# A change to a kernel

A Trainium2 kernel in raw Bass. Each change is traced through the code before it is run; then its result is given, and at the end why.

## The inputs

From the reference program:

~~~python
D_MODEL = 1024
BATCH = 1
SEQ = 256
DEPTH = 1
HEAD_DIM = 64
RMS_EPS = 1e-6
NEG_INF = -1e30
ATTN_SCALE = HEAD_DIM ** -0.5
POOL_WIDTH = 512
POOL_GROUPS = 4
POOL_GROUP_DIM = POOL_WIDTH // POOL_GROUPS
POOL_WINDOWS = (2, 4, 8, 16)
SWA_Q_HEADS = 8
SWA_KV_HEADS = 2
SWA_GROUP = SWA_Q_HEADS // SWA_KV_HEADS
SWA_WINDOW = 128
SWA_BLOCK = 128
SWA_WIDTH = SWA_Q_HEADS * HEAD_DIM
SWA_KV_WIDTH = SWA_KV_HEADS * HEAD_DIM
MOBA_HEADS = 8
MOBA_BLOCK = 256
MOBA_TOPK = 3
MOBA_Q_CHUNK = 64
MOBA_WIDTH = MOBA_HEADS * HEAD_DIM
N_BRANCH = 3
IN_SIZES = (POOL_WIDTH, POOL_WIDTH,
            SWA_WIDTH, SWA_KV_WIDTH, SWA_KV_WIDTH, SWA_WIDTH,
            MOBA_WIDTH, MOBA_WIDTH, MOBA_WIDTH, MOBA_WIDTH,
            N_BRANCH * D_MODEL)
IN_WIDTH = sum(IN_SIZES)
DEPTH_2 = 2
CHUNK = 64
LEFT_CHUNKS = 8
BAND_CHUNKS = LEFT_CHUNKS + 1
BAND = BAND_CHUNKS * CHUNK
MIX_WIDTH = D_MODEL
RWKV_WIDTH = MIX_WIDTH // 2
ATT_WIDTH = MIX_WIDTH - RWKV_WIDTH
DECAY_LORA = 64
def setup_inputs(seed=0):
    out = dict(first_inputs(seed))
    for name, value in second_inputs(seed + 1).items():
        if name != "x":
            out[name + "_2"] = value
    return out
def setup_inputs(seed=0):
    import zlib
    import numpy as np
    out = dict(_drawn_inputs(seed))
    spreads = {}
    factors = {'sink_logits': 8.0,
     'l0_a0_2': 3.565,
     'l0_k_k_2': 4.249,
     'l0_lnx_b_2': 6.618,
     'l1_pw1_b_2': 6.966,
     'l1_dw_b_2': 3.564,
     'l1_ln_b_2': 7.48,
     'l1_pw2_b_2': 4.721}
    for name, (base, spread) in spreads.items():
        noise = np.random.default_rng([zlib.crc32(name.encode()), seed]).standard_normal(out[name].shape)
        drawn = base * np.exp(spread * noise) if base else spread * noise
        out[name] = __import__('jax').numpy.asarray(drawn.astype(out[name].dtype))
    for name, factor in factors.items():
        out[name] = (out[name] * factor).astype(out[name].dtype)
    return out
~~~

## The kernel

This version passes the check below. Parts that the changes do not touch are left out, as marked.

~~~python
from contextlib import ExitStack
import math
import numpy as np
import concourse.bass as bass
from concourse import mybir
F32 = mybir.dt.float32
F32R = mybir.dt.float32r
ALU = mybir.AluOpType
ACT = mybir.ActivationFunctionType
AX_X = mybir.AxisListType.X
P = 128
T = 256
NT = T // P
DM = 1024
KC = DM // P
HD = 64
NEG = -1e30
SCALE = HD ** -0.5
UNIT = 2048
RAWS, WBUFS = 4, 3
C = 32
NCH = T // C
# ... lines 23 to 27 left out
UCOLS = 288
# ... lines 29 to 34 left out
def shape_constants():
    names, parts, at = {}, [], 0
    def put(name, a):
        nonlocal at
        a = np.asarray(a, np.float32)
        names[name] = (at, at + a.shape[1])
        parts.append(a)
        at += a.shape[1]
# ... lines 43 to 46 left out
    put("head_ones", (i // HD) == (j // HD))
# ... lines 48 to 51 left out
    r, c = i % C, np.arange(C)[None, :]
# ... lines 53 to 56 left out
    put("upinc32", ((i // C) == (j // C)) & (i <= j))
    keep = at
# ... lines 59 to 63 left out
    for p in range(4):
        put(f"unfold{p}", ((i == 32 * p) & (j < HD)) | ((i == 32 * p + 16) & (j >= HD)))
    put("scan_keep", np.tile((np.arange(T) % C != 0).astype(np.float32), (P, 4)))
    return names, keep, np.ascontiguousarray(np.concatenate(parts, 1))
CONST, NKEEP, CONSTS = shape_constants()
# ... lines 69 to 80 left out
class Plan:
    def __init__(self):
        self.units, self.uses, self.count, self.done = [], {}, [0] * 8, {}
        self.turn = 0
    def use(self, name, bank=None):
        if bank is None:
            bank = self.turn
            self.turn ^= 1
        assert name not in self.uses
        self.uses[name] = (bank, self.count[bank])
# ... lines 91 to 95 left out
def plan():
# ... lines 97 to 108 left out
        for b, bank in enumerate(banks):
# ... lines 110 to 153 left out
    for n, i in enumerate(RW_ORDER):
# ... lines 155 to 157 left out
        elif n == 1:
# ... lines 159 to 161 left out
        elif n == 3:
            s.use("kn", 6)
        elif n == 5:
# ... lines 165 to 180 left out
        for tt in range(NT):
# ... lines 182 to 184 left out
    for c in range(NCH):
        s.use(f"sae{c}", 2), s.use(f"sao{c}", 3)
        if c < NCH - 1:
            s.use(f"st{c}", 1)
# ... lines 189 to 193 left out
        elif c == 4:
# ... lines 195 to 242 left out
def build(nc, A, consts_d, ext_d, out_d):
    PL = plan()
    UNITS = PL.units
    NU = len(UNITS)
    UID = {u: n for n, u in enumerate(UNITS)}
    PARTIAL = [n for n in range(NU) if PL.done[n] is None]
# ... lines 249 to 255 left out
    with ctx:
# ... lines 257 to 286 left out
        banks = ctx.enter_context(nc.psum_tensor("banks", [P, 8, 512], F32))
# ... lines 288 to 291 left out
        at = CONST["mask_swa"][0]
        unfold = cst[:, at:at + 4 * P]
# ... lines 294 to 350 left out
        Bn, Kn, Vn = tiles(slot(3)), tiles(slot(10)), tiles(slot(11))
# ... lines 352 to 359 left out
        def S(c):
            if c == 0:
                return thb[:, 1, 0:T]
            place = extra_t if c < 4 else over[:, 2048:3072].rearrange("p (i n) -> p i n", i=2)
            return place[:, (c % 4) // 2, (c % 2) * 256:(c % 2) * 256 + 256]
        SA = tiles(slot(4))
# ... lines 366 to 376 left out
        def shifted(i):
            at = 5120 + (i % 3) * 8 * UCOLS
            return arena[:, at:at + 8 * UCOLS].rearrange("p (j q t) -> p j q t", j=2, q=4)
# ... lines 380 to 383 left out
        def bank(name):
            return banks[:, PL.uses[name][0], :]
        def wait_full(eng, name):
            b, n = PL.uses[name]
            eng.wait_ge(filled[b], n + 1)
        def wait_empty(eng, name):
            b, n = PL.uses[name]
            eng.wait_ge(emptied[b], n + 1)
        def full(name):
            return filled[PL.uses[name][0]]
        def empty(name):
            return emptied[PL.uses[name][0]]
        def wait_unit_used(eng, u):
            if PL.done[u] is None:
                eng.wait_ge(E("unit_summed"), PARTIAL.index(u) + 1)
            else:
                wait_full(eng, PL.done[u])
        def head_views(a):
            kind, h = divmod(a, 8)
            hp, pair = HD * (h % 2), h // 2
            q = (bq, cq, q2)[kind][hp:hp + HD, pair, :]
            if kind == 0:
                return q, bk[hp:hp + HD, pair // 2, :], bv[:, :, HD * (h // 4):HD * (h // 4) + HD]
            return q, (ck, k2)[kind - 1][hp:hp + HD, pair, :], (cv, v2)[kind - 1][:, :, HD * h:HD * h + HD]
        def exps_done(a):
            return 3 * min(a + 1, 8) + 2 * max(0, a - 7)
        def block_cols(tt, h):
            return slice(T * tt + C * (4 * (h % 2) + h // 2), T * tt + C * (4 * (h % 2) + h // 2) + C)
# ... lines 412 to 415 left out
        def grid(tile, at, *dims):
            return bass.AP(tensor=tile.tensor, offset=tile.offset + at, ap=[list(tile.ap[0])] + [list(d) for d in dims])
        def by_halves(tile):
            return tile.rearrange("p (h b j) -> p j h b", b=2, j=16)
        def by_chunk(ap):
            return ap.rearrange("p (c t) -> p c t", t=C)
        pcb = pcs[:, :].rearrange("p (c o) -> p c o", o=1).broadcast_to([P, 32, C])
# ... lines 423 to 428 left out
        def _(sp):
# ... lines 430 to 432 left out
            for n in range(NU):
# ... lines 434 to 436 left out
                rows, cols = {"TH": (512, 512), "N": (512, 512), "D": (256, 1024)}.get(kind, (1024, 256))
                if n >= RAWS:
                    sp.wait_ge(E("lo_split"), n - RAWS + 1)
                sp.dma_start(raw[:, n % RAWS, :].rearrange("p (j n) -> p j n", n=cols),
                             mat(w)[r:r + rows, c:c + cols].rearrange("(j p) n -> p j n", p=P))\
# ... lines 442 to 555 left out
        def _(act):
# ... lines 557 to 580 left out
            def squares(residual=None, gain=False, order=None):
                if order:
                    pass
                elif residual is None or residual.startswith("dn"):
# ... lines 585 to 587 left out
                for t, c in order:
                    if residual is None:
# ... lines 590 to 595 left out
                    if gain:
                        act.wait_ge(E("gained"), 2 * c + t + 1)
                        h = slice(t * DM + c * 512, t * DM + c * 512 + 512)
# ... lines 599 to 692 left out
            for g in range(2):
                r = slice(g * HD, (g + 1) * HD)
# ... lines 695 to 697 left out
            for g in range(2):
                act.dma_start(bk[(1 - g) * HD:(2 - g) * HD, g, :], bk[g * HD:(g + 1) * HD, g, :])\
# ... lines 700 to 702 left out
            def step():
                s = next(heads, None)
                if s is None:
# ... lines 706 to 745 left out
            for n, u in enumerate(RW_ORDER):
# ... lines 747 to 757 left out
                elif n == 1:
# ... lines 759 to 771 left out
                elif n == 2:
# ... lines 773 to 777 left out
                elif n == 3:
                    wait_full(act, "kn")
                    nc.scalar.activation(rk[:, 0:T], bank("kn")[:, 0:T], ACT.Sqrt).then_inc(empty("kn"), 1)
                elif n == 5:
# ... lines 782 to 785 left out
                    nc.scalar.activation(pcs[:, :], Lc[:, C - 1::C], ACT.Exp).then_inc(E("decay_exps"), 1)
# ... lines 787 to 791 left out
            transposed_out("vn", Vn)
# ... lines 793 to 798 left out
            transposed_out("kn", Kn)
            next_unit()
            transposed_out("bn", Bn)
# ... lines 802 to 838 left out
            def half(t):
                return slice(t * P, (t + 1) * P)
# ... lines 841 to 843 left out
            def group_deviation(t):
                wait_full(act, f"gv{t}")
                nc.scalar.activation(group_sd[:, half(t)], bank(f"gv{t}")[:, 0:P], ACT.Sqrt, scale=1.0 / HD, bias=EPSG)\
# ... lines 847 to 853 left out
                act.wait_ge(E("rwkv_out"), t + 1)
                nc.scalar.activation(yh[:, 0:4, half(t)], centred[:, :, half(t)], ACT.Copy).then_inc(E("rwkv_hi"), 1)
            rwkv_high(0)
            group_deviation(1)
            rwkv_high(1)
            for _ in range(2):
                next_unit()
            def ffn(tag, k0, residual):
                split_norm(tag)
                squares(residual)
                for i in range(FF_STEPS + 1):
                    if i < FF_STEPS:
                        next_unit()
                        k = k0 + i
                        for t in range(2):
                            wait_full(act, f"up{tag}_{i}_{t}")
                            nc.scalar.activation(thb[:, k % 2, t * T:(t + 1) * T], bank(f"up{tag}_{i}_{t}")[:, T:2 * T], ACT.Copy)\
                                .then_inc(E("hidden_low_rows"), 1)
                        act.wait_ge(E("hidden_squared"), k + 1)
                        if i >= 3:
                            wait_unit_used(act, UID[("D", DOWN[tag], 256 * (i - 3), 0)])
                        nc.scalar.activation(yh[:, 2 * (i % 3):2 * (i % 3) + 2, :], chunks(ytmp[:, k % 2, :]), ACT.Copy)\
                            .then_inc(E("hidden_hi"), 1)
                    if i >= 1:
                        next_unit()
            ffn("f0", 0, "wp")
            squares("dnf0", order=((0, 0), (1, 0)))
            split_norm("n4", (0, 1))
            squares("dnf0", order=((0, 1), (1, 1)))
            split_norm("n4", (2, 3))
            def taps_out(i):
                wait_full(act, f"taps{i}")
                for j in range(2):
                    c = 2 * i + j
                    nc.scalar.activation(acc[:, c, :], bank(f"taps{i}")[:, j * T:(j + 1) * T], ACT.Identity, scale=0.5,
                                         bias=vcol("l1_dw_b_2", c)).then_inc(empty(f"taps{i}") if j else E("convolved"), 1)
            for i in range(4):
                next_unit()
                if i == 3:
                    taps_out(0)
                for tag, dst, fn, scale, bias in (("pa", ytmp, ACT.Identity, 1.0, lambda c: vcol("l1_pw1_b_2", c)),
                                                  ("pb", thb, ACT.Tanh, 0.5, lambda c: hb[:, c:c + 1])):
                    if tag == "pb":
                        next_unit()
                    wait_empty(act, f"{tag}{i}")
                    for j in range(2):
                        h = dst[:, 0, j * T:(j + 1) * T]
                        nc.scalar.activation(h, h, fn, scale=scale, bias=bias(2 * i + j)).then_inc(E("glu_parts"), 1)
            next_unit()
            taps_out(1)
            wait_full(act, "lnc")
            nc.scalar.activation(ln_shift, bank("lnc")[:, 0:T], ACT.Copy, scale=2.0 / DM).then_inc(empty("lnc"), 1)
            mark(nc.scalar.activation(NMAX[:, 0:1], EPSL, ACT.Sqrt))
            def ln_square(first, n):
                nc.scalar.activation(lnsq[:, first:first + n, :], acc[:, first:first + n, :], ACT.Square)\
                    .then_inc(E("ln_squares"), 1)
            for k in range(2):
                act.wait_ge(E("ln_centred"), k + 1)
                ln_square(2 * k, 2)
            wait_empty(act, "taps2")
            ln_square(4, 2)
            wait_empty(act, "taps3")
            ln_square(6, 1)
            wait_empty(act, "taps3b")
            ln_square(7, 1)
            wait_full(act, "lnm")
            nc.scalar.activation(ln_mean_sq, bank("lnm")[:, 0:T], ACT.Square, scale=1.0 / DM).then_inc(E("ln_mean_sq"), 1)
            nc.scalar.activation(ln_rest, bank("lnm")[:, 0:T], ACT.Copy, scale=1.0 / DM).then_inc(empty("lnm"), 1)
            wait_empty(act, "lnv")
            nc.scalar.activation(lnsd, lnsd, ACT.Sqrt, bias=EPSL).then_inc(E("ln_deviation"), 1)
            def ln_tanh(c):
                act.wait_ge(E("ln_divided"), c // 2 + 1)
                nc.scalar.activation(lnsq[:, c, :], acc[:, c, :], ACT.Tanh, scale=hln[:, c:c + 1],
                                     bias=hln[:, 8 + c:9 + c]).then_inc(E("ln_tanh"), 1)
            def ln_affine(c):
                act.wait_ge(E("ln_tanh"), c + 1)
                nc.scalar.activation(acc[:, c, :], acc[:, c, :], ACT.Identity, scale=vcol("l1_ln_w_2", c),
                                     bias=vcol("l1_ln_b_2", c)).then_inc(E("ln_affine"), 1)
            def ln_hi(n, first, count):
                act.wait_ge(E("ln_silu"), n + 1)
                nc.scalar.activation(xh[:, first:first + count, :], lnsq[:, first:first + count, :], ACT.Copy, scale=0.5)\
                    .then_inc(E("ln_hi"), 1)
            ln_tanh(0), ln_tanh(1), ln_tanh(2)
            ln_hi(0, 0, 1), ln_hi(1, 1, 1)
            ln_tanh(3), ln_affine(2), ln_affine(3)
            ln_hi(2, 2, 2)
            ln_tanh(4), ln_tanh(5), ln_affine(4), ln_affine(5)
# ... lines 941 to 968 left out
        def _(dve):
# ... lines 970 to 989 left out
            def next_unit_half(i):
                u, h = unit[0] + 2, slice(i * UNIT // 2, (i + 1) * UNIT // 2)
# ... lines 992 to 1062 left out
            def scores(a):
# ... lines 1064 to 1068 left out
                elif 2 <= a < 18:
# ... lines 1070 to 1118 left out
            def heads_step(s, base, n):
# ... lines 1120 to 1122 left out
                elif s > 1:
# ... lines 1124 to 1272 left out
            for n, u in enumerate(RW_ORDER):
# ... lines 1274 to 1292 left out
                elif n == 2:
# ... lines 1294 to 1302 left out
                elif n == 3:
# ... lines 1304 to 1309 left out
                elif n == 5:
                    for i in range(2):
                        h = slice(512 * i, 512 * i + 512)
# ... lines 1313 to 1315 left out
            def masked(dst, use, par):
                m = const("up32").rearrange("p (a b j) -> p a b j", a=1, b=1).broadcast_to([P, NT, 4, C])
                wait_full(dve, use)
                nc.vector.tensor_tensor(
                    dst.rearrange("p (s e h j) -> p s e h j", s=NT, e=2, j=C)[:, :, par, :, :],
                    bank(use)[:, 0:T].rearrange("p (s h j) -> p s h j", s=NT, j=C), m, ALU.mult).then_inc(empty(use), 1)
# ... lines 1322 to 1401 left out
            nc.vector.memset(S(0), 0.0).then_inc(E("state_zeroed"), 1)
# ... lines 1403 to 1415 left out
            scores(20), scores(21)
            solved("Z1", 1)
            corner = const("corner").rearrange("p (b j) -> p b j", b=1).broadcast_to([P, 16, C])
            wait_full(dve, "EX")
            dve.wait_ge(E("r_scaled"), 1)
            nc.vector.tensor_tensor(by_chunk(EX), by_chunk(bank("EX")), corner, ALU.mult).then_inc(empty("EX"), 1)
            probabilities(20), probabilities(21)
            answers_out(18)
            solved("ZZ", 0)
            scores(22), scores(23)
            solved("ZZ", 1)
            probabilities(22), probabilities(23)
            answers_out(20)
            decayed = thb[:, 0, 0:T]
            def heads_of(ap):
                return ap.rearrange("p (h d) -> p h d", d=HD)
            for c in range(NCH):
                tt, pb = c // 4, 32 * (c % 4)
                if c < NCH - 1:
                    pc1 = pcs[:, c::NCH].rearrange("p (c o) -> p c o", o=1).broadcast_to([P, 4, HD])
                    if c:
                        wait_empty(dve, f"st{c - 1}")
                    mark(nc.vector.tensor_tensor(heads_of(decayed), heads_of(S(c)), pc1, ALU.mult))
                for par in range(2):
                    use = f"sa{'eo'[par]}{c}"
                    wait_full(dve, use)
                    nc.vector.tensor_tensor(heads_of(SA[pb:pb + C, tt, :])[:, par::2, :], heads_of(bank(use)[pb:pb + C, 0:T]),
                                            Z[pb:pb + C, 1, tt, par::2, :], ALU.add).then_inc(empty(use), 1)
                upto = const("upinc32").rearrange("p (o t) -> p o t", o=1).broadcast_to([P, 2, P])
                for par in range(2):
                    use = f"pr{'eo'[par]}{c}"
                    wait_full(dve, use)
                    at = 512 * (c // 2 % 2) + T * (c % 2)
                    nc.vector.tensor_tensor(products(2 * tt + par)[:, at:at + T].rearrange("p (h t) -> p h t", h=2),
                                            bank(use)[:, 0:T].rearrange("p (h t) -> p h t", h=2), upto, ALU.mult)\
                        .then_inc(empty(use), 1)
                if c < NCH - 1:
                    wait_full(dve, f"st{c}")
                    sync()
                    nc.vector.tensor_tensor(S(c + 1), bank(f"st{c}")[:, 0:T], decayed, ALU.add).then_inc(empty(f"st{c}"), 1)
                if c < 2:
                    next_unit_half(c)
                if c == 1:
                    answers_out(22)
                elif c == 2:
                    dve.wait_ge(E("bonus_shifted"), 4)
                    nc.vector.tensor_tensor(bonus, bonus, gT, ALU.mult).then_inc(E("bonus_gated"), 1)
            def half(ap, t):
                return chunks(ap)[:, :, t * P:(t + 1) * P]
            def centre(t):
                wait_full(dve, f"gm{t}")
                wait_empty(dve, f"y{t}")
                nc.vector.scalar_tensor_tensor(out=centred[:, :, t * P:(t + 1) * P], in0=bank(f"gm{t}").rearrange("p (c t) -> p c t", c=4),
                                               scalar=-1.0 / HD, in1=half(LD, t), op0=ALU.mult, op1=ALU.add)\
                    .then_inc(empty(f"gm{t}"), 1)
            def group_rstd(t):
                wait_empty(dve, f"gv{t}")
                sd = group_sd[:, t * P:(t + 1) * P]
                nc.vector.reciprocal(sd, sd).then_inc(E("group_rstd"), 1)
            def normalize(t):
                wait_full(dve, f"gv_b{t}")
                y = centred[:, :, t * P:(t + 1) * P]
                wait_empty(dve, f"gm{t}")
                nc.vector.tensor_tensor(y, y, bank(f"gv_b{t}").rearrange("p (c t) -> p c t", c=4), ALU.mult)\
                    .then_inc(empty(f"gv_b{t}"), 1)
            def gate_and_shift(t):
                y = centred[:, :, t * P:(t + 1) * P]
                wait_empty(dve, f"gv_b{t}")
                mark(nc.vector.tensor_tensor(y, y, half(gT, t), ALU.mult))
                sync()
                nc.vector.tensor_tensor(y, y, half(bonus, t), ALU.add).then_inc(E("rwkv_out"), 1)
            def rwkv_low(t):
                dve.wait_ge(E("rwkv_hi"), t + 1)
                r = slice(t * P, (t + 1) * P)
                nc.vector.tensor_tensor(yl[:, 0:4, r], centred[:, :, r], yh[:, 0:4, r].bitcast(F32), ALU.subtract)\
                    .then_inc(E("rwkv_lo"), 1)
            centre(0)
            next_unit()
# ... lines 1494 to 1514 left out
            def ffn(tag, k0):
                for i in range(FF_STEPS + 1):
                    if i < FF_STEPS:
# ... lines 1518 to 1520 left out
                        for t in range(2):
                            name = f"up{tag}_{i}_{t}"
                            dve.wait_ge(E("hidden_low_rows"), 2 * k + t + 1)
                            cols = slice(t * T, (t + 1) * T)
# ... lines 1525 to 1546 left out
            next_unit_half(0)
            ffn_add("f0", 1, 0), ffn_add("f0", 0, 1)
            next_unit_half(1)
            split_norm("n4", (0, 1))
            ffn_add("f0", 1, 1)
            dve.wait_ge(E("squares_summed"), summed[0] + 4)
            for t in range(NT):
                mean_squares(t).then_inc(E("mean_square"), 1)
            summed[0] += 4
            split_norm("n4", (2, 3))
            for t in range(NT):
                nc.vector.tensor_scalar(row_diag[:, t * P:(t + 1) * P], ident, rstd_of(t), None, ALU.mult)\
                    .then_inc(E("row_diag"), 1)
            dve.wait_ge(E("pad_zeroed"), 16)
            def glu(i):
                dve.wait_ge(E("glu_parts"), 4 * i + 4)
                nc.vector.scalar_tensor_tensor(out=upad[:, 2 * i:2 * i + 2, PAD:PAD + T], in0=chunks(thb[:, 0, 0:512]),
                                               scalar=1.0, in1=chunks(ytmp[:, 0, :]), op0=ALU.add, op1=ALU.mult)\
                    .then_inc(E("glu"), 1)
            def build_taps(i):
                if i >= 2:
                    wait_full(dve, f"taps{i - 2}")
                weights = dwt[:, :].rearrange("p (g b o) -> p g b o", g=TAP_GROUPS, o=1)[:, :, 8 * i:8 * i + 8, :]
                eye = const("eye32").rearrange("p (a b m) -> p a b m", a=1, b=1)
                nc.vector.tensor_tensor(tap_blocks(i), eye.broadcast_to([P, TAP_GROUPS, 8, 32]),
                                        weights.broadcast_to([P, TAP_GROUPS, 8, 32]), ALU.mult)\
                    .then_inc(E("taps_built"), 1)
            for i in range(4):
                next_unit()
                if i == 0:
                    wait_full(dve, "rb4")
                    nc.vector.tensor_copy(row_tile, bank("rb4")[:, 0:T]).then_inc(empty("rb4"), 1)
                    wait_empty(dve, "rb4")
                else:
                    dve.wait_ge(E("glu"), i)
                scaled_out(chunks(ytmp[:, 0, :]), f"pa{i}")
                next_unit()
                scaled_out(chunks(thb[:, 0, 0:512]), f"pb{i}")
                glu(i)
                if i < 3:
                    build_taps(i)
            next_unit()
            def on_pairs(col):
                return col.rearrange("p (o t) -> p o t", o=1).broadcast_to([P, 2, T])
            def pair(k):
                return acc[:, 2 * k:2 * k + 2, :]
            def two_halves(ap):
                mark(nc.vector.tensor_tensor(ap[:, 0:T], ap[:, 0:T], ap[:, T:2 * T], ALU.add))
            wait_empty(dve, "taps0"), wait_empty(dve, "taps1")
            wait_full(dve, "taps1")
            mark(nc.vector.tensor_tensor(chunks(ln_sums), pair(0), pair(1), ALU.add))
            sync()
            nc.vector.tensor_tensor(ln_sums[:, 0:T], ln_sums[:, 0:T], ln_sums[:, T:2 * T], ALU.add).then_inc(E("ln_early_sum"), 1)
            build_taps(3)
            wait_empty(dve, "lnc")
            for k in range(2):
                nc.vector.tensor_tensor(pair(k), pair(k), on_pairs(ln_shift), ALU.subtract).then_inc(E("ln_centred"), 1)
            for c in range(4):
                ins = nc.vector.tensor_scalar(ln_late[:, c, :], ln_shift, vcol("l1_dw_b_2", 4 + c), None, ALU.subtract)
                mark(ins)
            dve.wait_ge(E("pw2b_loaded"), 16)
            for s in range(NT):
                mark(nc.vector.tensor_tensor(xn[:, s, :], xn[:, s, :], pw2b, ALU.add))
            sync()
            def late_out(use, first, n):
                wait_full(dve, use)
                nc.vector.scalar_tensor_tensor(out=acc[:, first:first + n, :], in0=chunks(bank(use)[:, 0:n * T]), scalar=0.5,
                                               in1=ln_late[:, first - 4:first - 4 + n, :], op0=ALU.mult, op1=ALU.subtract)\
                    .then_inc(empty(use), 1)
            late_out("taps2", 4, 2)
            wait_empty(dve, "taps2")
            nc.vector.tensor_tensor(ln_sums[:, T:2 * T], acc[:, 4, :], acc[:, 5, :], ALU.add).then_inc(E("ln_late_sum"), 1)
            sq_sums = lnsq[:, 0:2, :]
            for k in (1, 2):
                dve.wait_ge(E("ln_squares"), k + 1)
                if k == 2:
                    sync()
                mark(nc.vector.tensor_tensor(sq_sums, sq_sums, lnsq[:, 2 * k:2 * k + 2, :], ALU.add))
            sync()
            nc.vector.tensor_tensor(ln_sq_sums, lnsq[:, 0, :], lnsq[:, 1, :], ALU.add).then_inc(E("ln_square_sum"), 1)
# ... lines 1627 to 1690 left out
            def end_add(n):
                name, cols = f"end{n}", slice(512 + T * n, 512 + T * n + T)
# ... lines 1693 to 1719 left out
        def _(pe):
            mm = nc.tensor.matmul
            seen = [0] * 8
            unit = [0]
            def take(name):
                b, n = PL.uses[name]
                assert n == seen[b], name
                seen[b] += 1
# ... lines 1728 to 1730 left out
            def give(ins, name):
                ins.then_inc(full(name), 1)
            def wait_chunk(source, k):
                if source == "merged":
                    pe.wait_ge(E("merged_lo"), k + 1)
                elif source == "ln":
                    pe.wait_ge(E("ln_lo"), (1, 2, 3, 3, 4, 4, 5, 5)[k])
                elif source:
# ... lines 1739 to 1751 left out
            def t_unit(name, source=None, halves=False, between=None):
# ... lines 1753 to 1759 left out
                for t, k in order:
# ... lines 1761 to 1764 left out
                    c = slice(t * P, (t + 1) * P)
# ... lines 1766 to 1768 left out
            def wide_unit(name, source=None, between=None):
# ... lines 1770 to 1776 left out
                for t, k in order:
# ... lines 1778 to 1781 left out
                    c = slice(t * P, (t + 1) * P)
# ... lines 1783 to 1786 left out
            def th_unit(names, chunk):
# ... lines 1788 to 1790 left out
                for t in range(4):
                    if t % 2 == 0:
                        out = take(names[t // 2])
                    for k in range(4):
                        c = slice(t * P, (t + 1) * P)
# ... lines 1796 to 1799 left out
            def nat_unit(names, half, ah=xh, al=xl, source=None, turn=None, part=None):
                turn = half if turn is None else turn
# ... lines 1802 to 1807 left out
                order = [(s, k) for s in (range(NT) if part is None else (part,)) for k in range(4)]
                if source == "ln":
                    order = [(s, k) for k in range(4) for s in range(NT)]
                for s, k in order:
                    if k == 0 and not turn:
                        take(names[s])
                    c, rows = 4 * half + k, slice(s * P, (s + 1) * P)
                    if s == 0:
                        wait_chunk(source, c)
                    ins = three(bank(names[s]), ah[:, c, rows], al[:, c, rows], h[:, k, :], l[:, k, :],
# ... lines 1818 to 1822 left out
            def first_units(names, half):
# ... lines 1824 to 1828 left out
                for term, (left, right) in enumerate(((xh, h), (xh, l), (xl, h))):
                    if term == 1:
                        pe.wait_ge(E("lo_split"), u + 1)
                    for k in range(4):
# ... lines 1833 to 1835 left out
                        elif term == 2:
                            wait_chunk("n0", c)
                        for s in range(NT):
                            ins = mm(outs[s], left[:, c, s * P:(s + 1) * P], right[:, k, :], start=(half, term, k) == (0, 0, 0),
# ... lines 1840 to 1865 left out
            def row_transposes(tag, residual, c):
                for q in (2 * c, 2 * c + 1):
                    out = take(f"{tag}_t{q}")
                    for s in range(NT):
# ... lines 1870 to 1873 left out
                        rows = gained[:, s * DM:(s + 1) * DM] if tag == "n2" else xn[:, s, :]
                        for i in range(2):
                            k = 2 * q + i
                            ins = nc.tensor.transpose(out[:, i * T + s * P:i * T + s * P + P], rows[:, k * P:k * P + P], ident)
# ... lines 1878 to 1902 left out
            def answered_pair(first):
# ... lines 1904 to 1907 left out
                for r in range(2):
                    for par in range(2):
                        o = out[HD * par:HD * par + HD, 0:T]
# ... lines 1911 to 1960 left out
            def step():
                s = next(heads, None)
                if s is not None:
# ... lines 1964 to 2022 left out
            for n, u in enumerate(RW_ORDER):
# ... lines 2024 to 2030 left out
                elif n == 1:
                    pe.wait_ge(E("lora_loaded"), 48)
                    pe.wait_ge(E("xw_tanh"), 1)
                    for i in range(2):
                        outs = [take(f"z{i}"), take(f"a{i}")]
                        for j in range(2):
                            c = 2 * i + j
                            last = [mm(out[:, j * T:(j + 1) * T], lora[rows, m, c * P:(c + 1) * P], xwa[rows, :],
                                       start=True, stop=True)
                                    for out, rows, m in ((outs[0], slice(0, 64), 0), (outs[1], slice(64, 128), 1))]
# ... lines 2041 to 2048 left out
                elif n == 3:
                    pe.wait_ge(E("kk_squares"), 1)
                    head_rows("kn", rk)
                elif n == 5:
# ... lines 2053 to 2055 left out
            def htile(ap, tt, h):
                hp = HD * (h % 2)
                return ap[hp:hp + HD, (h // 2) * T + tt * P:(h // 2) * T + tt * P + P]
# ... lines 2059 to 2064 left out
            def chunk_rows(i):
                return slice(C * i, C * i + C)
            def gram(name, left, right):
                outs = [take(f"{name}{par}") for par in range(2)]
                for p in range(4):
                    for tt in range(NT):
                        cols = slice(tt * P + C * p, tt * P + C * p + C)
                        last = [mm(outs[par][chunk_rows(i), cols], htile(left, tt, 2 * p + par)[:, chunk_rows(i)],
                                   htile(right, tt, 2 * p + par)[:, chunk_rows(i)], start=True, stop=True)
# ... lines 2074 to 2076 left out
            def cross_products():
                out = take("EX")
                for h in range(16):
                    cols = slice(C * h, C * h + C)
# ... lines 2081 to 2084 left out
            def values_first(tt):
                out = take(f"AV{tt}")
                for h in range(8):
                    for i in range(4):
                        r = chunk_rows(i)
                        ins = mm(out[r, h * HD:(h + 1) * HD], AK[r, block_cols(tt, h)], Vn[r, tt, h * HD:(h + 1) * HD],
                                 start=True, stop=True)
                give(ins, f"AV{tt}")
            def solve(name, tt, left):
                for n in range(2):
                    out = take(f"{name}{tt}_{n}")
                    for h in range(4 * n, 4 * n + 4):
                        for i in range(4):
                            r = chunk_rows(i)
                            ins = mm(out[r, (h % 4) * P:(h % 4 + 1) * P].rearrange("p (w d) -> p w d", w=2),
                                     left[r, block_cols(tt, h)], Z[r, :, tt, h, :], start=name == "Z1" and h % 4 == 0,
                                     stop=True, skip_group_check=True)
# ... lines 2102 to 2162 left out
            def attention_part(c, s, ks):
# ... lines 2164 to 2168 left out
                rows = slice(s * P, (s + 1) * P)
                for k in ks:
                    ins = three(out, yh[:, 4 + k, rows], yl[:, 4 + k, rows], h[:, k, :], l[:, k, :], k == 0, False)
                if s == 1 and ks[-1] == 3:
                    ins.then_inc(E("unit_summed"), 1)
            def rwkv_part(c, s, ks=range(4)):
                u = UID[("N", "l0_w_out_2", 0, 512 * c)]
                if s == 0 and ks[0] == 0:
                    arrived(u)
                if c == 0:
                    pe.wait_ge(E("rwkv_lo"), s + 1)
                h, l = w_views(u, 512)
                rows = slice(s * P, (s + 1) * P)
                for k in ks:
                    ins = three(bank(f"wp{c}_{s}"), yh[:, k, rows], yl[:, k, rows], h[:, k, :], l[:, k, :], False, k == 3)
                if ks[-1] == 3:
                    give(ins, f"wp{c}_{s}")
            def both_parities(one, n=4):
                for p in range(n):
                    last = [one(p, par) for par in range(2)]
                return last
            def state_part(tt, j0, j1, start):
                for j in range(j0, j1):
                    c = 4 * tt + j
                    def answered(p, par):
                        hp = HD * par
                        return mm(bank(f"y{tt}")[hp:hp + HD, p * P + j * C:p * P + (j + 1) * C],
                                  S(c)[hp:hp + HD, p * HD:(p + 1) * HD], rTil[hp:hp + HD, p * T + c * C:p * T + (c + 1) * C],
                                  start=start and j == 0 and p == 0, stop=False)
                    both_parities(answered)
            def product_part(tt, left, off, stop):
                def answered(p, par):
                    h, hp = 2 * p + par, HD * par
                    return mm(bank(f"y{tt}")[hp:hp + HD, p * P:(p + 1) * P], left[:, tt, h * HD:(h + 1) * HD],
                              products(2 * tt + par)[:, off + p * P:off + (p + 1) * P], start=False, stop=stop and p == 3)
                return both_parities(answered)[1]
            def first_half_outputs(c):
                if c == 4:
                    take("y0")
                    state_part(0, 0, 4, True)
                elif c == 5:
                    product_part(0, SA, 0, False)
                else:
                    give(product_part(0, Vn, 512, True), "y0")
            for c in range(NCH):
                tt, pb = c // 4, 32 * (c % 4)
                rows = slice(pb, pb + C)
                def state_mm(left, right, start):
                    def one(p, par):
                        h = 2 * p + par
                        hc = slice(h * HD, (h + 1) * HD)
                        return mm(bank(f"st{c}")[HD * par:HD * par + HD, p * HD:(p + 1) * HD],
                                  left[rows, tt, hc], right[rows, tt, hc], start=start and p == 0, stop=not start and p == 3)
                    return one
                def recalled(p, par):
                    hp = HD * par
                    return mm(outs[par][rows, p * HD:(p + 1) * HD], WT[tt][hp:hp + HD, p, pb:pb + C],
                              S(c)[hp:hp + HD, p * HD:(p + 1) * HD], start=True, stop=True)
                def received(p, par):
                    h = 4 * (c % 2) + 2 * p + par
                    return mm(outs[par][:, p * P:(p + 1) * P], htile(kTil if c // 2 % 2 else bTil, tt, h), htile(rTil, tt, h),
                              start=True, stop=True)
                if c:
                    wait_empty(pe, f"st{c - 1}")
                if c == 4:
                    wait_empty(pe, "wt1")
                outs = [take(f"sa{e}{c}") for e in "eo"]
                for par, ins in enumerate(both_parities(recalled)):
                    give(ins, f"sa{'eo'[par]}{c}")
                if c < NCH - 1:
                    take(f"st{c}")
                    both_parities(state_mm(Kn, Vn, True))
                outs = [take(f"pr{e}{c}") for e in "eo"]
                for par, ins in enumerate(both_parities(received, 2)):
                    give(ins, f"pr{'eo'[par]}{c}")
                if c == 1:
                    answered_pair(22)
                if c == 0:
                    turned(22)
                    for n in range(2):
                        wait_empty(pe, f"ZZ1_{n}")
                    states_transposed(1)
                if c < NCH - 1:
                    wait_empty(pe, f"sae{c}"), wait_empty(pe, f"sao{c}")
                    give(both_parities(state_mm(Bn, SA, False))[1], f"st{c}")
                if c < 3:
                    wait_empty(pe, f"o{9 + c}")
                if c < 4:
                    for s, ks in (((0, (0, 1)),), ((0, (2,)),), ((0, (3,)), (1, (0,))), ((1, (1, 2, 3)),))[c]:
                        attention_part(0, s, ks)
                elif c < NCH - 1:
                    first_half_outputs(c)
            def group_mean(t):
                wait_empty(pe, f"y{t}")
                give(mm(take(f"gm{t}").rearrange("p (c t) -> p c t", c=4), head_ones, YT[:, :, t * P:(t + 1) * P],
                        start=True, stop=True), f"gm{t}")
            def group_variance(t):
                pe.wait_ge(E("gn_squares"), t + 1)
                out = take(f"gv{t}")
                for p in range(4):
                    ins = mm(out[32 * p:32 * p + 32, 0:P], head_ones[:, 48:80], ysq[:, p, t * P:(t + 1) * P], start=True, stop=True)
                give(ins, f"gv{t}")
            def unfold_group(t):
                pe.wait_ge(E("group_rstd"), t + 1)
                out = take(f"gv_b{t}")
                for p in range(4):
                    ins = mm(out[:, p * P:(p + 1) * P], unfold[:, p * P:(p + 1) * P], group_sd[:, t * P:(t + 1) * P],
                             start=True, stop=True)
                give(ins, f"gv_b{t}")
            group_mean(0)
            take("y1")
            state_part(1, 0, 4, True)
            wait_empty(pe, f"sae{NCH - 1}"), wait_empty(pe, f"sao{NCH - 1}")
            product_part(1, SA, 0, False)
            wait_empty(pe, f"pre{NCH - 1}"), wait_empty(pe, f"pro{NCH - 1}")
            give(product_part(1, Vn, 512, True), "y1")
            group_variance(0)
            attention_part(1, 0, range(4))
            unfold_group(0)
            group_mean(1)
            attention_part(1, 1, range(4))
            group_variance(1)
            rwkv_part(0, 0, range(2))
# ... lines 2292 to 2298 left out
            def ffn(tag, k0):
                def down(u, j, quarters):
# ... lines 2301 to 2303 left out
                    for s, c in quarters:
                        b, name, rs = 4 + 2 * s + c, f"dn{tag}_{2 * s + c}", slice(s * P, (s + 1) * P)
                        if j == 0:
                            pe.wait_ge(emptied[b], PL.uses[name][1])
                            seen[b] += 1
                        last = FF_STEPS - 2 if (tag, s, c) == ("f1", 1, 1) else FF_STEPS - 1
                        for k in range(2):
                            cs = slice(512 * c, 512 * c + 512)
# ... lines 2312 to 2316 left out
                def narrow_end(u, j):
                    h, l = w_views(u, DM)
                    buf, rs = 2 * (j % 3), slice(P, 2 * P)
                    for n in range(2):
                        out, cs = take(f"end{n}")[:, 0:T], slice(512 + T * n, 512 + T * n + T)
# ... lines 2322 to 2325 left out
                for i in range(FF_STEPS + 1):
# ... lines 2327 to 2330 left out
                        continue
                    u, j = unit[0], i - 1
                    arrived(u)
                    if j < FF_STEPS - 2 or (tag == "f0" and j == FF_STEPS - 2):
                        down(u, j, rows_first).then_inc(E("unit_summed"), 1)
                    elif tag == "f0":
                        down(u, j, columns_first[:3])
                        row_transposes("n4", "dnf0", 0)
                        down(u, j, columns_first[3:])
                    elif j == FF_STEPS - 2:
                        down(u, j, rows_first[:3])
                    else:
                        down(u, j, rows_first[:2])
                        down(u - 1, j - 1, rows_first[3:])
                        down(u, j, rows_first[2:3])
                        narrow_end(u, j)
            ffn("f0", 0)
            def conv_taps(i):
                pe.wait_ge(E("taps_built"), i + 1)
                pe.wait_ge(E(f"rows_shifted{i % 3}"), 256 * (i // 3 + 1))
                for j in range(2):
                    conv_half(i, j, f"taps{i}", not j, j)
            def conv_half(i, j, use, first, last):
                out = take(use) if first else bank(use)
                cols = slice(0, T) if first else slice(T, 2 * T)
                for g in range(TAP_GROUPS):
                    for q in range(4):
                        ins = mm(out[32 * q:32 * q + 32, cols], tap_blocks(i)[:, g, 4 * j + q, :],
                                 shifted(i)[:, j, q, SHIFTS * g:SHIFTS * g + T], start=g == 0, stop=g == TAP_GROUPS - 1)
                if last:
                    give(ins, use)
            for i in range(4):
                if i == 0:
                    t_unit("pa0", "n4", halves=True, between=lambda: row_transposes("n4", "dnf0", 1))
                    pe.wait_ge(E("row_diag"), 2 * NT)
                    give(mm(take("rb4")[:, 0:T], const("ones"), row_diag, start=True, stop=True), "rb4")
                else:
                    t_unit(f"pa{i}")
                t_unit(f"pb{i}")
                if i == 2:
                    conv_taps(0)
            conv_taps(1)
            ones = const("ones")
            pe.wait_ge(E("taps_built"), 3)
            pe.wait_ge(E("rows_shifted2"), 256)
            conv_half(2, 0, "taps2", True, False)
            pe.wait_ge(E("ln_early_sum"), 1)
            give(mm(take("lnc")[:, 0:T], ones, ln_sums[:, 0:T], start=True, stop=True), "lnc")
            conv_half(2, 1, "taps2", False, True)
            pe.wait_ge(E("taps_built"), 4)
            pe.wait_ge(E("rows_shifted0"), 512)
            conv_half(3, 0, "taps3", True, True)
            sums, squares = take("lnm")[:, 0:T], take("lnv")[:, 0:T]
            pe.wait_ge(E("ln_late_sum"), 1)
            mm(sums, ones, ln_sums[:, T:2 * T], start=True, stop=False)
            pe.wait_ge(E("ln_square_sum"), 1)
            mm(squares, ones, ln_sq_sums, start=True, stop=False)
            conv_half(3, 1, "taps3b", True, True)
            wait_empty(pe, "taps3")
            mm(sums, ones, acc[:, 6, :], start=False, stop=False)
            pe.wait_ge(E("ln_squares"), 4)
            mm(squares, ones, lnsq[:, 6, :], start=False, stop=False)
            wait_empty(pe, "taps3b")
            give(mm(sums, ones, acc[:, 7, :], start=False, stop=True), "lnm")
            pe.wait_ge(E("ln_squares"), 5)
            give(mm(squares, ones, lnsq[:, 7, :], start=False, stop=True), "lnv")
            for _ in range(LN_PRODUCTS):
                mm(banks[:, 2, :], ones, cst[:, 0:512], start=True, stop=True)
            def pointwise(c, half, ks, rows):
                h, l = w_views(pw_unit + 2 * half + c, 512)
                for s, k in [(s, k) for s in rows for k in ks] if half else [(s, k) for k in ks for s in rows]:
                    if (half, k) == (0, 0):
                        take(f"pw{c}_{s}")
                    if c == 0 and s == 0:
                        wait_chunk("ln", 4 * half + k)
                    at, r = 4 * half + k, slice(s * P, (s + 1) * P)
                    ins = three(bank(f"pw{c}_{s}"), xh[:, at, r], xl[:, at, r], h[:, k, :], l[:, k, :],
                                (half, k) == (0, 0), (half, k) == (1, 3))
                    if (half, k) == (1, 3):
                        give(ins, f"pw{c}_{s}")
# ... lines 2411 to 2441 left out
~~~

## The check

Each version is built for the chip and then run in the instruction-level simulator with its race detector on. The run must end, and the outputs must be finite and agree with the reference within bounds. A version can fail by a data race, a semaphore race, a deadlock, NaN or inf, wrong values, a read of memory that it has not written, or a refusal by the build. The simulator fills memory that was never written with NaN and refuses most reads of bytes that still belong to an earlier tile. The race detector takes semaphore waits and drains, with what follows from them, as order. Queue order serves between TensorE's matmuls and transposes, except in the row-tile case below; on another engine it does not order a compute instruction's write after an earlier compute instruction's read, whatever the distance. It also counts as data races, when nothing orders them, two engines on one PSUM bank and 32-partition quadrant, reads included; two matmuls from different row tiles of one tiling mode into one bank and quadrant; and two Pool instructions in which different Q7 cores both read or both write the same 16 partitions, the cores being counted from each operand's start partition. A wait on an engine's compute instruction covers its earlier compute instructions. Most reads of SBUF or PSUM bytes last written under another tensor's name are refused, padding included.

## Change 1, to the kernel above

~~~diff
--- before.py
+++ after.py
@@ -1452,7 +1452,7 @@
                 if c < NCH - 1:
                     wait_full(dve, f"st{c}")
                     sync()
-                    nc.vector.tensor_tensor(S(c + 1), bank(f"st{c}")[:, 0:T], decayed, ALU.add).then_inc(empty(f"st{c}"), 1)
+                    nc.vector.tensor_tensor(S(c + 1), bank(f"st{c}")[:, T * (c % 2):T * (c % 2) + T], decayed, ALU.add).then_inc(empty(f"st{c}"), 1)
                 if c < 2:
                     next_unit_half(c)
                 if c == 1:
@@ -2213,13 +2213,18 @@
             for c in range(NCH):
                 tt, pb = c // 4, 32 * (c % 4)
                 rows = slice(pb, pb + C)
-                def state_mm(left, right, start):
+                def state_mm(left, right, at):
                     def one(p, par):
-                        h = 2 * p + par
-                        hc = slice(h * HD, (h + 1) * HD)
-                        return mm(bank(f"st{c}")[HD * par:HD * par + HD, p * HD:(p + 1) * HD],
-                                  left[rows, tt, hc], right[rows, tt, hc], start=start and p == 0, stop=not start and p == 3)
+                        h, r = 2 * p + par, slice(32 * (at % 4), 32 * (at % 4) + C)
+                        hc, to = slice(h * HD, (h + 1) * HD), T * (at % 2) + p * HD
+                        return mm(bank(f"st{at}")[HD * par:HD * par + HD, to:to + HD], left[r, at // 4, hc], right[r, at // 4, hc],
+                                  start=left is Kn and at % 2 == 0 and p == 0, stop=left is Bn and p == 3, skip_group_check=True)
                     return one
+                def received_values(first, n):
+                    for p in range(4):
+                        for at in range(first, first + n):
+                            for par in range(2):
+                                state_mm(Kn, Vn, at)(p, par)
                 def recalled(p, par):
                     hp = HD * par
                     return mm(outs[par][rows, p * HD:(p + 1) * HD], WT[tt][hp:hp + HD, p, pb:pb + C],
@@ -2235,9 +2240,11 @@
                 outs = [take(f"sa{e}{c}") for e in "eo"]
                 for par, ins in enumerate(both_parities(recalled)):
                     give(ins, f"sa{'eo'[par]}{c}")
-                if c < NCH - 1:
+                if c % 2 and c < NCH - 1:
+                    seen[PL.uses[f"st{c}"][0]] += 1
+                elif c < NCH - 1:
                     take(f"st{c}")
-                    both_parities(state_mm(Kn, Vn, True))
+                    received_values(c, 2 if c < NCH - 2 else 1)
                 outs = [take(f"pr{e}{c}") for e in "eo"]
                 for par, ins in enumerate(both_parities(received, 2)):
                     give(ins, f"pr{'eo'[par]}{c}")
@@ -2250,7 +2257,7 @@
                     states_transposed(1)
                 if c < NCH - 1:
                     wait_empty(pe, f"sae{c}"), wait_empty(pe, f"sao{c}")
-                    give(both_parities(state_mm(Bn, SA, False))[1], f"st{c}")
+                    give(both_parities(state_mm(Bn, SA, c))[1], f"st{c}")
                 if c < 3:
                     wait_empty(pe, f"o{9 + c}")
                 if c < 4:
~~~

### Trace

1. Hunks in order.
 - DVE: the sum `S(c + 1) = bank(st{c}) + decayed` now reads columns `T*(c%2)` to `T*(c%2)+T` of the bank, so 0:256 for even c and 256:512 for odd c.
 - PE `state_mm`: it takes a chunk number `at` in place of a start flag. Operand rows, output bank name, output columns and `start` now derive from `at`, and `skip_group_check=True` is added.
 - PE `received_values`: new; it loops p, then `at`, then par, over one or two chunks of Kn/Vn products.
 - PE main loop: at even c < 7 it takes `st{c}` and issues Kn/Vn products for chunks c and c+1 (only c at c = 6). At odd c < 7 it only adds 1 to `seen`.
 - PE main loop: the Bn/SA products call `state_mm(Bn, SA, c)`.
 Buffers: PSUM bank 1 (`s.use(f"st{c}", 1)`), Kn, Vn, Bn, SA, S; semaphores filled[1] and emptied[1].

2. Columns and size. A bank is 512 fp32. Each chunk needs 4 p × 64 = 256 columns. For at = 0, `to` = 0, 64, 128, 192; for at = 1, `to` = 256, 320, 384, 448, ending at 512. The DVE reads 0:256 for c = 0, 256:512 for c = 1, 0:256 for c = 6. Writer and reader name the same columns, inside one bank. VectorE has one PSUM input here, and the other, `decayed`, is in SBUF, which is legal.

3. Row selection. The old code used `rows = slice(32*(c%4), ...)` and tt = c // 4. The new code gives at = 0: rows 0:32, tt 0; at = 3: rows 96:128, tt 0; at = 4: rows 0:32, tt 1; at = 6: rows 64:96, tt 1. For the Bn/SA call at = c, so the operands are unchanged. Kn and Vn of chunk c+1 are read one trip earlier than before. Both are whole tiles produced by `transposed_out("kn", Kn)` and `transposed_out("vn", Vn)` ahead of the scan; their chunk 0 rows of tt 0 are already read in trip 0, and chunk 1 lies in the same tt. At c = 4 the pair 4, 5 is in tt 1, which the old trip 4 read too. No tt is reached earlier than in the old version, since pairs never straddle 3 and 4.

4. Do the accumulate bits survive sharing a bank? At c = 0 the order is (p 0, at 0, par 0), (p 0, at 0, par 1), (p 0, at 1, par 0), (p 0, at 1, par 1), then p = 1. `start` holds only for `left is Kn and at % 2 == 0 and p == 0`: the first two instructions. Par 0 outputs partitions 0-63, par 1 outputs 64-127, so the first clears quadrants 0 and 1 of the bank and the second clears quadrants 2 and 3. Every later Kn product finds clear bits on its own columns and overwrites; Bn/SA then finds them set and adds. The Trainium skill's PSUM page allows this idiom of one clear on the first matmul with disjoint columns. At c = 6 the single chunk has at % 2 == 0, so it clears too. If executed strictly in order, the arithmetic is right.

5. Semaphore counts. `give` still fires once per `st{c}`, c = 0..6, and the DVE still increments `empty(st{c})` once per c. At odd c, `seen` gains 1 in place of the `take`, so the next `take("st2")` sees the expected number provided the printed uses of bank 1 are those in this stretch; the plan's lines 189 to 193 are left out. At odd c the loop head still waits `wait_empty(pe, f"st{c - 1}")`. At c = 1, therefore, Bn/SA into columns 256:512 starts only after the DVE has read columns 0:256 of the same bank. At c = 2 the clearing matmul comes after `wait_empty(pe, "st1")`. No count goes unmet.

6. PE writes beside the DVE read of bank 1. `give` sits on the last par-1 product of Bn/SA for c, and the pair's Kn products were all issued before it. Between that `give` and the next loop head no printed line writes bank 1 (attention_part writes wp0_*, whose bank is not printed). TensorE matmuls complete in program order by the skill's account. This place is not where harm arises.

7. Row tiles. A matmul's row tile is set by where its stationary and moving operands start in SBUF. Kn/Vn slices have 32 rows, so chunk 0 uses row tile 0, chunk 1 row tile 32, chunk 2 row tile 64, chunk 3 row tile 96. Question: do two different row tiles now write the same bank and quadrant with nothing but queue order between them?
 In trip 0: (p 0, at 0, par 0) runs from row tile 0 into bank 1, partitions 0-63. Two instructions later (p 0, at 1, par 0) runs from row tile 32 into bank 1, partitions 0-63, columns 256:320. Both have K = 32 and 64 output partitions, hence one tiling mode. They share quadrants 0 and 1 of bank 1. Par 1 does the same in quadrants 2 and 3.

8. Is anything between them? `received_values` contains three nested loops and the call `state_mm(Kn, Vn, at)(p, par)`; `one` contains only the `mm`. There is no wait, and the first semaphore increment for the bank is on the Bn/SA product at the end of the trip. Queue order does not serve across row tiles. Disjoint columns do not help, since the PSUM page measures collisions per bank and quadrant and reports the collision error for different row tiles at 4 or more fp32 columns; these have 64.

9. Did the earlier form meet the same condition? There, one trip's Kn/Vn and Bn/SA products all used `rows` of the same chunk, one row tile; the next chunk's tile began only after `wait_empty(pe, f"st{c - 1}")`, whose DVE increment follows `wait_full`. The other small-K loops keep tiles apart: `recalled` and `received` send par 0 and par 1 to separate banks, `state_part` sends row tiles 0 and 64 to partitions 0-63 and 64-127, and `solve` writes `out[r, ...]` from `left[r, ...]`. The interleaving is new with this diff.

10. A second instance follows. After the chunk 1 products (row tile 32), Bn/SA for c = 0 (row tile 0) writes the same bank. It is preceded by `wait_empty` on sae0/sao0, but those answer DVE work that waited on `recalled`, issued before `received_values`; they do not cover the Kn products of chunk 1.

11. Ranking. Columns, bits, counts and row slices hold. The unordered row-tile pair in trips 0, 2 and 4 is fixed by the instruction stream, so no schedule removes it, and it arises at c = 0 before any other suspect place. Value damage would be a consequence of the same collision. The forecast is a data race: a PSUM conflict between matmuls of row tiles 0 and 32 in bank 1.

Verdict before the run: it fails with a data race (chance of passing: 5 in 100).

### Result

The version failed with a data race.

~~~text
PsumBankConflict: PSUM bank conflict (core 0): PE WRITE(banks) and the earlier PE WRITE(banks) both use PSUM bank 1, partitions 0-31, and nothing orders them: the earlier instruction is PE instruction #2544 and engine PE is only synchronized with PE instructions through #2531. PSUM collision: two Tensor Engine matmuls from different row tiles (stationary operands at SBUF partitions 0 and 32, tiling mode 32x64) write the same PSUM bank quadrant (partitions 0-63 and 0-63) without ordering. The PE array runs different row tiles of one tiling mode concurrently; on trn2 this is NRT error 1004 (PSUM_COLLISION) at 4 or more fp32 columns per matmul and silently wrong sums at 1-2 columns.
Prior Instruction I-6582 :  PE Matmult wait:S[emptied1]>=27 out=[dt.float32@banks_set+512:[[4096, 64], [1, 64]]] in=[dt.float32@arena_set+11264:[[13312, 32], [1, 64]], dt.float32@arena_set+10240:[[13312, 32], [1, 64]]] start_tensor_calc=True stop_tensor_calc=False tile_size=(32, 64) tile_position=(0, 0) 
Current Instruction I-6584 :  PE Matmult out=[dt.float32@banks_set+768:[[4096, 64], [1, 64]]] in=[dt.float32@arena_set+437248:[[13312, 32], [1, 64]], dt.float32@arena_set+436224:[[13312, 32], [1, 64]]] start_tensor_calc=False stop_tensor_calc=False tile_size=(32, 64) tile_position=(32, 0) 
~~~

## Trying a fix

Steps 7, 8 and 10 found it: #2544 (I-6582) is chunk 0's Kn product, row tile 0; I-6584 is chunk 1's, row tile 32, both in bank 1. Each change of row tile between these products in bank 1 needs a wait or an explicit drain; issuing the odd chunk first lets the `pr` replies supply the wait.

~~~diff
--- before.py
+++ after.py
@@ -2219,11 +2219,7 @@
                         hc, to = slice(h * HD, (h + 1) * HD), T * (at % 2) + p * HD
                         return mm(bank(f"st{at}")[HD * par:HD * par + HD, to:to + HD], left[r, at // 4, hc], right[r, at // 4, hc],
-                                  start=left is Kn and at % 2 == 0 and p == 0, stop=left is Bn and p == 3, skip_group_check=True)
+                                  start=left is Kn and (at % 2 == 1 or at == NCH - 2) and p == 0, stop=left is Bn and p == 3,
+                                  skip_group_check=True)
                     return one
-                def received_values(first, n):
-                    for p in range(4):
-                        for at in range(first, first + n):
-                            for par in range(2):
-                                state_mm(Kn, Vn, at)(p, par)
                 def recalled(p, par):
                     hp = HD * par
@@ -2245,5 +2241,5 @@
                 elif c < NCH - 1:
                     take(f"st{c}")
-                    received_values(c, 2 if c < NCH - 2 else 1)
+                    both_parities(state_mm(Kn, Vn, c + 1 if c < NCH - 2 else c))
                 outs = [take(f"pr{e}{c}") for e in "eo"]
                 for par, ins in enumerate(both_parities(received, 2)):
@@ -2258,4 +2254,7 @@
                 if c < NCH - 1:
                     wait_empty(pe, f"sae{c}"), wait_empty(pe, f"sao{c}")
+                    if c % 2 == 0 and c < NCH - 2:
+                        wait_empty(pe, f"pre{c}"), wait_empty(pe, f"pro{c}")
+                        both_parities(state_mm(Kn, Vn, c))
                     give(both_parities(state_mm(Bn, SA, c))[1], f"st{c}")
                 if c < 3:
~~~

The odd chunk's products precede the `pr` gives, so waiting for `pre{c}` and `pro{c}` to empty covers them before the even chunk's row tile starts. The next trip's `wait_empty` on `st{c - 1}` covers the return. DVE empties both `pr` banks before waiting for `st{c}`, so no deadlock arises. The clear moves to the first products issued; counts stay. The main risk is a hidden fault, such as reading one half while the other half's group is open. Chance of passing: 86 in 100.

The patched version passed the check.

The pass confirms that no unordered row-tile pair is left in bank 1 and that the moved clear gives right sums; the patched version was not run on a chip. The patch cures the fault and keeps the two halves and the early odd chunk. It gives up issuing the pair together: at c = 0, 2 and 4 the even chunk's `Kn`/`Vn` and `Bn`/`SA` products now also wait for `pre{c}` and `pro{c}` to empty.

## Why change 1 failed

The deciding rule stands in the Trainium skill's PSUM page, the message and the check's text: two row tiles of one tiling mode need ordering in one bank and quadrant, and queue order is not enough. Before the change, one trip's products into `st{c}` shared `rows`, and `wait_empty(pe, f"st{c - 1}")` ordered the next trip's tile. A chip would be harmed: these products have 64 fp32 columns, and the page measured error 1004 from 4 up (not run here).

The trace in hindsight. The forecast of the trace was right, by the right cause. Steps 7 and 8 decided it, and step 9 gave the true protection in the passing form. Step 5 marked plan lines left out; the patched version keeps the bare addition to `seen`, and its pass bears the counts out. It also bears out the single clear of step 4, though with the clear on the odd chunk's products for the three pairs. Step 10's second pair was never tested alone, and in the failing version it crosses, at c = 0 only, the left-out bodies of `turned(22)` and `states_transposed`. In the patched version the `pr` waits come before `Bn`/`SA`, so they order that pair too.

To carry over. When a change interleaves or hoists matmuls with fewer than 128 contraction rows into a shared PSUM bank, list each one's operand start partition and output quadrants; two row tiles of one tiling mode on one bank and quadrant need an order that follows from semaphore waits or drains, even at disjoint columns.
